# A change to a kernel

A Trainium2 kernel in raw Bass. Each change is traced through the code before it is run; then its result is given, and at the end why.

## The inputs

From the reference program:

~~~python
D_MODEL = 1024
BATCH = 1
SEQ = 512
DEPTH = 2
GRID_W = 64
CTX_LEN = 256
N_EVEN = (DEPTH + 1) // 2
N_ODD = DEPTH // 2
N_MOD = 6
ATT_WIDTH = D_MODEL // 2
HY_WIDTH = D_MODEL - ATT_WIDTH
ATT_V_DIM = 128
ATT_HEADS = ATT_WIDTH // ATT_V_DIM
ATT_QK_DIM = ATT_V_DIM // 2
Q_COLS = ATT_HEADS * 2 * ATT_QK_DIM
K_COLS = ATT_HEADS * 2 * ATT_QK_DIM
V_COLS = ATT_HEADS * ATT_V_DIM
KV_START = Q_COLS
HY_START = Q_COLS + K_COLS + V_COLS
HY_COLS = 3 * HY_WIDTH
IN_COLS = HY_START + HY_COLS
Q_BLOCK = 128
ROPE_BASE = 10000.0
HY_POS_EMB = 33
HY_FILTER_HIDDEN = 64
HY_SHORT_CONV = 3
HY_DECAY_TARGET = 1e-2
HY_FAST_DECAY_PCT = 0.3
HY_SLOW_DECAY_PCT = 1.5
HY_FILTER_STD = 0.005
POOL_WINDOWS = (2, 4, 8, 16)
POOL_GROUPS = len(POOL_WINDOWS)
POOL_GROUP_DIM = D_MODEL // POOL_GROUPS
D_FF = 4 * D_MODEL
NORM_EPS = 1e-6
SUBLN_EPS = 1e-5
LRU_WIDTH = D_MODEL
LRU_BLOCKS = 8
LRU_BLOCK_W = LRU_WIDTH // LRU_BLOCKS
CONV_W = 4
LRU_C = 8.0
MLA_HEADS = 8
QK_NOPE = 128
QK_ROPE = 64
def setup_inputs(seed=0):
    out = dict(first_inputs(seed))
    for name, value in second_inputs(seed + 1).items():
        if name != "x":
            out[name + "_2"] = value
    return out
def setup_inputs(seed=0):
    import zlib
    import numpy as np
    out = dict(_drawn_inputs(seed))
    spreads = {}
    factors = {'norm1_g': 3.292,
     'mix_b_out': 6.543,
     'lam_q1': 7.462,
     'lam_k1': 3.005,
     'lam_q2': 8.0,
     'lam_k2': 6.724,
     'subln_g': 5.003,
     'hy_conv_b': 8.0,
     'hy_pos_b1': 8.0,
     'hy_freq1': 8.0,
     'hy_pos_b2': 7.807,
     'hy_freq2': 8.0,
     'pool_scale': 4.847,
     'conv_b_2': 4.994,
     'lru_ba_2': 47.095,
     'lru_bx_2': 21.934,
     'q_norm_g_2': 8.0,
     'kv_norm_g_2': 8.0,
     'final_norm_g_2': 26.456}
    for name, (base, spread) in spreads.items():
        noise = np.random.default_rng([zlib.crc32(name.encode()), seed]).standard_normal(out[name].shape)
        drawn = base * np.exp(spread * noise) if base else spread * noise
        out[name] = jnp.asarray(drawn.astype(out[name].dtype))
    for name, factor in factors.items():
        out[name] = (out[name] * factor).astype(out[name].dtype)
    return out
~~~

## The kernel

This version passes the check below. Parts that the changes do not touch are left out, as marked.

~~~python
import math
import numpy as np
import concourse.bass as bass
from concourse import mybir
D, T, C = 1024, 512, 256
P = 128
KD = D // P
FF = 4 * D
F2 = -(-8 * D // (3 * 256)) * 256
SLOT = 2048
ADA_COLS = 384
ADA_N = 6 * D // ADA_COLS
ADA_DEEP = 4
CTX_ADA_N = -(-2 * D // ADA_COLS)
# ... lines 15 to 51 left out
        self.first, self.pairs, self.ada = first, pairs, ada
class Stage:
    def __init__(self, index, name, slots, kt, mt):
        self.index, self.name, self.slots, self.kt, self.mt = index, name, slots, kt, mt
# ... lines 56 to 58 left out
def make_stages():
# ... lines 60 to 62 left out
        st.slot0, st.evac0, st.staged0 = slot, evac, staged
# ... lines 64 to 68 left out
    for layer, first in ((1, 5), (2, 9), (3, 18)):
        for i in range(4):
            layer_of[first + i] = layer
    steps = ADA_N
    for st in stages:
        layer = layer_of.get(st.index)
        if layer is None or layer_of.get(st.index - 1) != layer:
            c = 0
        left = ADA_N - c if layer else 0
# ... lines 78 to 81 left out
        for first, pairs in [(0, 0), (1, 0), (2, (st.slots - 2) // 2)] + [(s, 0) for s in range(2 + (st.slots - 2) // 2 * 2, st.slots)]:
            if not pairs:
                ada = (layer, c, steps) if first == 1 and left else None
                n = 1 if ada else 0
                st.parts.append(Part(first, 0, ada))
            else:
                n = min(pairs, left)
                if n:
                    st.parts.append(Part(first, n, (layer, c, steps)))
                if pairs - n:
                    st.parts.append(Part(first + 2 * n, pairs - n, None))
            c, steps, left = c + n, steps + n, left - n
    assert steps == 4 * ADA_N
# ... lines 95 to 97 left out
        self.sem = ctx.enter_context(nc.semaphore(name))
        self.step, self.raised, self.seen, self.shift = step, 0, {}, {}
    def next(self, me, n=1):
        self.seen[me.name] = self.seen.get(me.name, 0) + n
        return self.seen[me.name] * self.step
class Engine:
# ... lines 104 to 114 left out
    def repeat(self, rounds, body):
        before = self.done.raised
        with self.e.Fori(0, rounds) as i:
            if self.per:
                self.done.shift[self.name] = i * self.per
            body(i)
        self.done.shift.pop(self.name, None)
        per = self.done.raised - before
        assert per == (self.per or 0), (self.name, per, self.per)
        self.done.raised += per * (rounds - 1)
        self.last = (self.done, self.done.raised)
def plus(i, per, count):
    return count if i is None else i * per + count
def pick(ap, index, i, per):
    if i is None:
        return ap[:, index, :]
    return ap[:, bass.ds(i * per + index, 1), :].rearrange("p a t -> p (a t)")
def build(nc, a, out):
# ... lines 133 to 137 left out
    with ctx:
        base0 = (nc.sbuf_base + 31) // 32 * 32
        total = (nc.sbuf_bytes_remaining - 64) // 4
        ctx.enter_context(nc.sbuf_tensor("slab", [P, total], f32))
        cursor = [base0]
        def place(name, shape, dt=f32, at=None):
            size = 4 * int(np.prod(shape[1:]))
            where = cursor[0] if at is None else at
            if at is None:
                cursor[0] += (size + 31) // 32 * 32
                assert cursor[0] <= base0 + 4 * total, (name, cursor[0])
# ... lines 149 to 152 left out
        raw = place("w_raw", [P, 2, SLOT])
# ... lines 154 to 160 left out
        ada_w = place("ada_w", [P, 2, 4 * ADA_COLS])
        extra = place("extra", [P, 6, T], at=ada_at)
# ... lines 163 to 169 left out
        acc = place("ada_acc", [P, ADA_COLS])
        vec = place("vec", [P, VEC_N])
        mods = place("mods", [P, 2, 48])
        modc = place("mods_ctx", [P, 3 * CTX_ADA_N])
        sc = place("sig_c", [P, 16])
        sc2 = place("silu_c", [P, 8, 2])
# ... lines 176 to 181 left out
        hid_h = place("hidden_hi", [P, 16, T], f32r, at=big_at)
        hid_l = place("hidden_lo", [P, 16, T], f32r, at=big_at + 4 * 16 * T)
        ch = place("ctx_hi", [P, KD, C], f32r, at=small_at)
        cl = place("ctx_lo", [P, KD, C], f32r, at=small_at + 4 * KD * C)
# ... lines 186 to 191 left out
        ps = ctx.enter_context(nc.psum_tensor("psum", [P, 8, T], f32))
        def B(i, n=T):
            return ps[:, i, 0:n]
# ... lines 195 to 197 left out
        def S(name, step=1):
            if name not in signals:
                signals[name] = Signal(nc, ctx, name, step)
            return signals[name]
        def L(name):
            return S(name, 16)
        w_loaded = [L("w_loaded0"), L("w_loaded1")]
        w_split = S("w_split")
        slot_done = S("slot_done")
        evacuated = S("evacuated")
# ... lines 208 to 213 stand in the diff
        mixed, mlp1, mlp2 = stages[0:5], stages[5:9], stages[9:13]
        hybrid = [stages[13:22], stages[22:31]]
# ... lines 216 to 219 left out
        steps1 = [(hd, q) for hd in range(HEADS1) for q in range(T // P)]
        def rows1(n):
# ... lines 222 to 227 stand in the diff
        def _(eng):
            me = engines["sync"]
# ... lines 230 to 247 stand in the diff
                    eng.dma_start(ada_w[:, half, :], src).then_inc(ada_loaded[half].sem, 16)
            def load_slot(st, s, i):
                g = st.slot0 + s
                if g >= 2:
                    eng.wait_ge(w_split.sem, plus(i, 2, g - 1))
                w = a["w%d" % st.index]
                src = w[s, :, :] if i is None else w[bass.ds(i * 2 + s, 1), :, :].rearrange("a p n -> p (a n)")
                eng.dma_start(raw[:, g % 2, 0:st.floats], src).then_inc(w_loaded[g % 2].sem, 16)
            def load_stage(st):
                for part in st.parts:
                    if not part.pairs:
                        load_slot(st, part.first, None)
# ... lines 260 to 262 left out
                    with eng.Fori(0, part.pairs) as i:
                        load_slot(st, part.first, i)
                        load_slot(st, part.first + 1, i)
# ... lines 266 to 270 left out
            for n in range(2):
                load_first_ada(n)
# ... lines 273 to 287 stand in the diff
            load(small[0:33, 6, 0:64], a["pos_w1"], "filter_loaded")
            load(extra[0:33, 0, :], a["pos_z"], "filter_loaded")
            load(small[0:64, 6, 64:128], a["pos_w2"], "filter_loaded")
            load(small[0:64, 4:6, :], a["pos_w3"].rearrange("p (a n) -> p a n", a=2), "filter_loaded")
# ... lines 292 to 297 stand in the diff
            eng.wait_ge(slot_done.sem, stages[9].slot0)
            load(big[:, 8:12, :], a["pool_inv"].rearrange("g p t -> p g t"), "pool_loaded")
            load(big[:, 12:16, :], a["pool_w"].rearrange("p (a n) -> p a n", a=4), "pool_loaded")
            for st in mlp2:
                load_stage(st)
            for l in range(2):
# ... lines 304 to 310 stand in the diff
                for pair in range(HEADS2 // 2):
                    if pair:
# ... lines 313 to 325 left out
            eng.wait_ge(L("stored").sem, 16 * (KD))
        @block.gpsimd
        def _(eng):
# ... lines 329 to 332 left out
            def split(st, s, i):
                g, n = st.slot0 + s, st.floats
                r = g % 2
                eng.wait_ge(w_loaded[r].sem, plus(i, 16, 16 * (g // 2 + 1)))
                if g >= 2:
                    eng.wait_ge(slot_done.sem, plus(i, 2, g - 1))
                eng.tensor_tensor(wh[:, r, 0:n], raw[:, r, 0:n], zero[:, 0:1].broadcast_to([P, n]), ALU.add).then_inc(me.done.sem, 1)
                eng.wait_ge(me.done.sem, plus(i, 2, g + 2))
                eng.tensor_tensor(wl[:, r, 0:n], raw[:, r, 0:n], wh[:, r, 0:n].bitcast(f32),
                                  ALU.subtract).then_inc(w_split.sem, 1)
            for st in stages:
                for part in st.parts:
                    if not part.pairs:
                        split(st, part.first, None)
                        continue
                    with eng.Fori(0, part.pairs) as i:
                        split(st, part.first, i)
                        split(st, part.first + 1, i)
        @block.tensor
        def _(eng):
            me = engines["tensor"]
            me.e = eng
            mm = nc.tensor.matmul
            freed = {}
            def three(o, w_h, w_l, x_h, x_l, first, last):
                mm(o, w_h, x_h, start=first, stop=False)
                mm(o, w_h, x_l, start=False, stop=False)
                return mm(o, w_l, x_h, start=False, stop=last)
            def slot(st, s, i, x_h, x_l, wait_k=None):
                g = st.slot0 + s
                r = g % 2
                eng.wait_ge(w_split.sem, plus(i, 2, g + 1))
                if g >= 2:
                    eng.wait_ge(evacuated.sem, plus(i, 2 * st.outs, freed[g - 2]))
                freed[g] = st.evac0 + (s + 1) * st.outs
                if st.name == "v":
                    for o in range(KEYS1 // P):
                        dst = ps[:, 2 * r + (0, 1, 4)[o // 2], (o % 2) * 256:(o % 2) * 256 + 256]
# ... lines 371 to 388 left out
            def ada_columns(n, i=None):
                eng.wait_ge(acc_ready.sem, plus(i, 1, n + 1 - ADA_N))
                for j in range(3):
# ... lines 392 to 410 stand in the diff
                        slot(st, part.first, None, x_h, x_l, next_k if part.first == 0 and first_waits else None)
                        if part.ada:
                            ada_columns(part.ada[2])
                        continue
                    with eng.Fori(0, part.pairs) as i:
                        slot(st, part.first, i, x_h, x_l)
                        slot(st, part.first + 1, i, x_h, x_l)
                        if part.ada:
                            ada_columns(part.ada[2], i)
                    for s in range(part.first + 2 * part.pairs - 2, part.first + 2 * part.pairs):
                        freed[st.slot0 + s] = st.evac0 + (s + 1) * st.outs
# ... lines 422 to 427 left out
            def square_sums(tiles, n=T):
                for k in range(tiles):
                    eng.wait_ge(S("sq_ready").sem, S("sq_ready").next(me))
                    ins = mm(B(6, n), ones[:], sq[:, k % 2, 0:n], start=k == 0, stop=k == tiles - 1)
                    if k < tiles - 1:
                        me.count(ins.then_inc(S("sq_used").sem, 1), S("sq_used"))
                me.count(ins.then_inc(S("ssq_ready").sem, 1), S("ssq_ready"))
            eng.wait_ge(S("consts_ready").sem, S("consts_ready").next(me))
# ... lines 436 to 446 stand in the diff
            products(mixed[1], xh, xl)
            products(mixed[2], xh, xl, False)
            products(mixed[3], xh, xl, False)
            def scores1(n):
                hd, q = steps1[n]
                for c in range(2):
                    eng.wait_ge(S("exp1").sem, max(0, 2 * (n - 1) + c + 1))
                    r = slice(64 * c, 64 * c + 64)
                    mm(ps[:, 2 * c, :], big[r, hd, q * P:(q + 1) * P], KT1[r, hd, 0:T], start=True, stop=True)
                    me.count(mm(ps[:, 2 * c + 1, 0:C], big[r, hd, q * P:(q + 1) * P],
                                           KT1[r, hd, T:KEYS1], start=True, stop=True).then_inc(S("scores1").sem, 1), S("scores1"))
            eng.wait_ge(S("proj1_ready").sem, S("proj1_ready").next(me))
            scores1(0)
            for n, (hd, q) in enumerate(steps1):
# ... lines 461 to 463 left out
                eng.wait_ge(S("turned1").sem, max(0, n))
                for j in range(KEYS1 // P):
# ... lines 466 to 471 stand in the diff
                    for j in range(KEYS1 // P):
                        ins = mm(B(6), big[:, 10 + j, hd * P:(hd + 1) * P], small[:, j, :], start=j == 0, stop=j == 5)
                    me.count(ins.then_inc(S("values1").sem, 1), S("values1"))
                    eng.wait_ge(S("osq1").sem, S("osq1").next(me))
                    me.count(mm(B(7), ones[:], sq[:, 0, :], start=True, stop=True).then_inc(S("osum1").sem, 1), S("osum1"))
            eng.wait_ge(L("filter_loaded").sem, L("filter_loaded").next(me, 5))
            eng.wait_ge(S("head1").sem, HEADS1)
            me.count(mm(ps[0:64, 0, :], small[0:33, 6, 0:64], extra[0:33, 0, :], start=True, stop=True).then_inc(S("pos_out").sem, 1), S("pos_out"))
            eng.wait_ge(S("sines").sem, S("sines").next(me))
            me.count(mm(ps[0:64, 1, :], small[0:64, 6, 64:128], extra[0:64, 1, :], start=True, stop=True).then_inc(S("pos_out").sem, 1), S("pos_out"))
            eng.wait_ge(S("sines").sem, S("sines").next(me))
            for t in range(4):
                eng.wait_ge(S("taps_used").sem, max(0, t - 1))
                for half in range(2):
                    ins = mm(B(2 + 2 * (t % 2) + half), extra[0:64, 2, t * P:(t + 1) * P], small[0:64, 4 + half, :],
                             start=True, stop=True)
                me.count(ins.then_inc(S("taps").sem, 1), S("taps"))
            for j in range(4):
                eng.wait_ge(S("u_turned").sem, max(0, j - 1))
                for t in range(4):
                    ins = nc.tensor.transpose(ps[:, 6 + j % 2, t * P:(t + 1) * P], big[:, 20 + j, t * P:(t + 1) * P], ident[:])
                me.count(ins.then_inc(S("u_turns").sem, 1), S("u_turns"))
            eng.wait_ge(L("dft_loaded").sem, L("dft_loaded").next(me, 2))
            eng.wait_ge(S("taps_used").sem, 4)
            eng.wait_ge(S("u_turned").sem, 4)
            for t in range(4):
                ins = mm(ps[0:1, 6, :], big[:, 4 + t, 0:1], big[:, 8 + t, :], start=t == 0, stop=t == 3)
            me.count(ins.then_inc(S("nyquist").sem, 1), S("nyquist"))
            for n in range(16):
                which, part, f = n // 8, n // 4 % 2, n % 4
                eng.wait_ge(S("spectrum_out").sem, max(0, n - 3))
                for t in range(4):
                    src = small[:, t, :] if which else big[:, 8 + 4 * part + t, :]
                    ins = mm(B(n % 4), big[:, 4 * part + t, f * P:(f + 1) * P], src, start=t == 0, stop=t == 3)
                me.count(ins.then_inc(S("spectrum").sem, 1), S("spectrum"))
            eng.wait_ge(L("dft_back_loaded").sem, L("dft_back_loaded").next(me))
            for f in range(4):
                eng.wait_ge(S("product_ready").sem, S("product_ready").next(me))
                for j in range(4):
                    mm(B(4 + j), big[:, 8 + f, j * P:(j + 1) * P], big[:, f, :], start=f == 0, stop=False)
                    ins = mm(B(4 + j), big[:, 12 + f, j * P:(j + 1) * P], small[:, 4 + f, :], start=False, stop=f == 3)
                    if f == 3:
                        me.count(ins.then_inc(S("conv_out").sem, 1), S("conv_out"))
            products(mixed[4], xh, xl)
# ... lines 516 to 518 left out
            eng.wait_ge(L("pool_loaded").sem, L("pool_loaded").next(me, 2))
            for n in range(KD):
# ... lines 521 to 523 left out
                for k in range(2):
                    at = (2 * g + k) * 256 + m * P
                    ins = mm(B(4 + n % 2), big[:, 12 + at // T, at % T:at % T + P], big[:, 2 * g + k, :],
# ... lines 527 to 531 left out
            for l in range(2):
                square_sums(KD)
                products(hybrid[l][0], xh, xl)
                eng.wait_ge(L("lru_loaded").sem, L("lru_loaded").next(me))
                gates = [(st, s) for st in hybrid[l][1:4] for s in range(st.slots)]
                for n, (st, s) in enumerate(gates):
                    if n >= 2:
# ... lines 539 to 541 left out
                        mm(B(4), LRU_W[:, t, :], big[:, t, :], start=True, stop=True)
                        me.count(mm(B(5), LRU_W[:, 8 + t, :], big[:, t, :], start=True, stop=True).then_inc(S("gates_out").sem, 1), S("gates_out"))
# ... lines 544 to 547 left out
                for pair in range(HEADS2 // 2):
                    eng.wait_ge(L("proj_loaded").sem, L("proj_loaded").next(me, 2))
# ... lines 550 to 552 left out
                    for o in range(9):
                        eng.wait_ge(S("proj_evacuated").sem, max(0, evac + o - 3 if o >= 4 else evac))
                        if o < 3:
                            for k in range(2):
                                ins = mm(B(o % 4), big[:, 16 + k, o * P:(o + 1) * P], big[:, 24 + k, :],
                                         start=k == 0, stop=k == 1)
                        elif o < 5:
                            ins = mm(B(o % 4), big[:, 18, (o - 3) * P:(o - 2) * P], big[:, 26, :], start=True, stop=True)
                        else:
                            t = o - 5
                            ins = mm(B(o % 4, 256), big[:, 26, t * P:(t + 1) * P], big[:, 18, 256:512], start=True, stop=True)
# ... lines 564 to 567 left out
                    def scores2(n):
                        hd, q = (n % 8) // 4, n % 4
                        keys = (q + 1) * P
                        eng.wait_ge(S("exp2").sem, max(0, n - 1))
                        r = slice(64 * hd, 64 * hd + 64)
                        mm(B(4 + n % 2, keys), big[:, 19 + hd, q * P:keys], big[:, 22 + hd, 0:keys], start=True, stop=False)
                        me.count(mm(B(4 + n % 2, keys), big[r, 21, q * P:keys], big[r, 27, 0:keys],
                                               start=False, stop=True).then_inc(S("scores2").sem, 1), S("scores2"))
                    scores2(n0)
                    for n in range(n0, n0 + 8):
                        hd, q = (n % 8) // 4, n % 4
# ... lines 579 to 582 left out
                        for j in range(q + 1):
                            ins = nc.tensor.transpose(ps[:, 6, j * P:(j + 1) * P],
                                                      big[:, 30 + n % 2, j * P:(j + 1) * P], ident[:])
                        me.count(ins.then_inc(S("turns2").sem, 1), S("turns2"))
                        if q == 3:
                            eng.wait_ge(S("turned2").sem, n + 1)
                            eng.wait_ge(S("head2").sem, max(0, n // 4))
                            for j in range(4):
                                ins = mm(ps[:, 7, j * P:T], V2[:, j, hd * P:(hd + 1) * P], extra[:, j, j * P:T],
# ... lines 592 to 598 left out
        def _(eng):
# ... lines 600 to 619 left out
            def evacuate(st, part, fn):
                def one(j, i):
                    g = st.slot0 + part.first + j
                    eng.wait_ge(slot_done.sem, plus(i, 2, g + 1))
                    for o in range(st.outs):
                        q = st.staged0 + (part.first + j) * st.outs + o
                        if st.staged and q >= 2:
                            eng.wait_ge(staging_used.sem, plus(i, 2 * st.outs, q - 1))
                        fn(part.first + j, o, g % 2, staging[:, q % 2, :]).then_inc(evacuated.sem, 1)
# ... lines 629 to 647 left out
            eng.wait_ge(L("vec_loaded").sem, L("vec_loaded").next(me))
# ... lines 649 to 656 left out
            me.count(act(lame, ps[:, 7, 0:2], ACT.Exp).then_inc(S("lam_exp").sem, 1), S("lam_exp"))
            eng.wait_ge(*me.own())
            eng.wait_ge(L("x_loaded").sem, L("x_loaded").next(me))
            norm_root([h[:, k, :] for k in range(KD)], T, D, eps6)
            norm_his(T, [xh[:, k, :] for k in range(KD)], mods[:, 0, 0:8])
            eng.wait_ge(L("ctx_loaded").sem, L("ctx_loaded").next(me))
# ... lines 663 to 677 left out
                        eng.wait_ge(S("turns1").sem, max(0, n - 1))
# ... lines 679 to 687 left out
            for n, (hd, q) in enumerate(steps1):
                if n + 1 < len(steps1):
                    exps1(n + 1)
                eng.wait_ge(S("turns1").sem, n + 1)
                if q == 0:
                    eng.wait_ge(S("values1").sem, max(0, hd))
                me.count(act(small[:, 0:6, q * P:(q + 1) * P],
                                        ps[:, 4:6, :].rearrange("p a t -> p (a t)")[:, 0:KEYS1].rearrange("p (j t) -> p j t", t=P),
                                        ACT.Copy).then_inc(S("turned1").sem, 1), S("turned1"))
                eng.wait_ge(*me.own())
                if q == T // P - 1:
                    eng.wait_ge(S("values1").sem, max(0, hd + 1))
# ... lines 700 to 717 left out
            me.count(act(sq[0:1, 0, :], ps[0:1, 6, :], ACT.Copy, scale=V("dft_scale", p=1)).then_inc(S("nyquist_read").sem, 1), S("nyquist_read"))
# ... lines 719 to 831 left out
        def _(eng):
# ... lines 833 to 862 left out
            def rope(dst, src, cos, sin, free=None):
                me.count(v.stream_shuffle(t1[:], src, [(j + 16) % 32 for j in range(32)]).then_inc(me.done.sem, 1), me.done)
                eng.wait_ge(*me.own())
                me.count(v.tensor_tensor(sq[:, 1, :], src, cos, ALU.mult).then_inc(me.done.sem, 1), me.done)
# ... lines 867 to 888 left out
            def staged(st, s, o, i, fn):
                q = st.staged0 + s * st.outs + o
                eng.wait_ge(evacuated.sem, plus(i, 2 * st.outs, st.evac0 + s * st.outs + o + 1))
                fn(staging[:, q % 2, :], q)
                if i is None:
                    eng.wait_ge(staging_used.sem, q + 1)
            def used(ins, q, i=None, st=None, wait=False):
                ins.then_inc(staging_used.sem, 1)
                me.last = (staging_used, q + 1)
                if wait:
                    eng.wait_ge(staging_used.sem, plus(i, 2 * st.outs if st else 0, q + 1))
            def ada_products(layer, n, i=None):
                s = sc2[:, :, 0] if layer < 2 else V("c_2", 0, 8)
                for half in range(2):
                    eng.wait_ge(ada_loaded[half].sem, plus(i, 16, 16 * (n + 1 - ADA_N)))
                    for k in range(4):
                        w = ada_w[:, half, k * ADA_COLS:(k + 1) * ADA_COLS]
                        kk = 4 * half + k
                        if kk == 0:
                            ins = v.tensor_scalar(acc[:], w, s[:, 0:1], None, ALU.mult)
                        else:
                            ins = v.scalar_tensor_tensor(acc[:], w, s[:, kk:kk + 1], acc[:], ALU.mult, ALU.add)
                        if kk == 7:
                            ins.then_inc(acc_ready.sem, 1)
# ... lines 913 to 923 stand in the diff
                    dst, bias = mods[:, layer % 2, 3 * c:3 * c + 3], vec[:, b0:b0 + 3]
                else:
                    dst = mods[:, layer % 2, bass.ds(i * 3 + 3 * c, 3)]
                    bias = vec[:, bass.ds(i * 3 + b0, 3)]
# ... lines 928 to 934 stand in the diff
                    if part.ada:
                        ada_products(part.ada[0], part.ada[2], i)
                    for s in slots:
                        body(s, i)
                    if part.ada:
                        ada_store(*part.ada, i)
                if not part.pairs:
                    whole(None, [part.first])
                    return
                me.per = per * 2 + (6 if part.ada else 0)
                me.repeat(part.pairs, lambda i: whole(i, [part.first, part.first + 1]))
                me.per = None
            def mlp(section, gate):
                for st in section:
# ... lines 949 to 951 left out
                    for part in st.parts:
                        def body(s, i):
                            if st.kt == KD:
                                k = s * (2 if st.name == "up" else 1)
                                eng.wait_ge(x_ready.sem, x0 + k) if i is None else \
                                    eng.wait_ge(x_ready.sem, plus(i, 4 if st.name == "up" else 2, x0 + k))
                            if st.name == "up":
                                for o in range(2):
                                    k = 2 * s + o
                                    def fn(x, q):
                                        if o:
                                            eng.wait_ge(x_ready.sem, plus(i, 4, x0 + k))
# ... lines 964 to 969 left out
                            elif st.name == "gateup":
                                q = st.staged0 + 2 * s
                                eng.wait_ge(evacuated.sem, plus(i, 4, st.evac0 + 2 * s + 2))
# ... lines 973 to 983 left out
            def mods_column(gate, s, i):
                buf, col = gate
                if i is None:
                    return mods[:, buf, col + s:col + s + 1]
                return mods[:, buf, bass.ds(i * 2 + col + s, 1)]
            def add_out(st, gate):
                buf, col = gate
                for part in st.parts:
                    for o in range(2):
                        m = 2 * part.first + o
                        staged(st, part.first, o, None, lambda x, q: used(
                            v.scalar_tensor_tensor(h[:, m, :], x, mods[:, buf, col + m:col + m + 1], h[:, m, :],
                                                   ALU.mult, ALU.add), q))
            def gains(dst, scale, g=None):
                if g is None:
# ... lines 999 to 1013 left out
            eng.wait_ge(L("vec_loaded").sem, L("vec_loaded").next(me))
# ... lines 1015 to 1018 left out
            me.count(v.tensor_tensor(sc2[:, :, 0], sc[:, 0:8], V("c", 0, 8), ALU.mult).then_inc(me.done.sem, 1), me.done)
            eng.wait_ge(*me.own())
            me.count(v.tensor_tensor(sc2[:, :, 1], sc[:, 8:16], V("c_ctx", 0, 8), ALU.mult).then_inc(S("silu_ready").sem, 1), S("silu_ready"))
# ... lines 1022 to 1029 stand in the diff
            me.count(v.tensor_tensor(sp[:, 1, :], sp[:, 2, :], ap, ALU.max).then_inc(S("sp_abs").sem, 1), S("sp_abs"))
            eng.wait_ge(*me.own())
            eng.wait_ge(S("sp_exp").sem, S("sp_exp").next(me))
# ... lines 1033 to 1071 left out
            eng.wait_ge(L("rope1_loaded").sem, L("rope1_loaded").next(me))
            eng.wait_ge(L("vbias_loaded").sem, L("vbias_loaded").next(me))
            for s in range(2):
                for o in range(2):
                    staged(mixed[0], s, o, None, lambda x, q: used(rope(big[:, 2 * s + o, :], x, big[:, 28, :], big[:, 29, :]), q))
            for s in range(2):
                for o in range(4):
                    hd = 2 * s + o % 2
                    if o < 2:
                        staged(mixed[1], s, o, None, lambda x, q: used(rope(KT1[:, hd, 0:T], x, big[:, 28, :], big[:, 29, :]), q))
                    else:
                        staged(mixed[1], s, o, None, lambda x, q: used(v.tensor_copy(KT1[:, hd, T:KEYS1], x[:, 0:C]), q))
            for s in range(2):
                for o in range(6):
                    c = slice(s * 256, s * 256 + 256)
                    staged(mixed[2], s, o, None, lambda x, q: used(
                        v.tensor_tensor(big[:, 10 + o, c], x[:, 0:256], big[:, 30, c], ALU.add), q))
            for s in range(6):
                for o in range(2):
# ... lines 1091 to 1102 left out
                    staged(mixed[3], s, o, None, conv)
            me.count(v.tensor_copy(cols[:, 29:30], cols[:, 30:31]).then_inc(S("proj1_ready").sem, 1), S("proj1_ready"))
            eng.wait_ge(*me.own())
            def max1(n):
                for c in range(2):
                    at = 2 * (n % 2) + c
                    eng.wait_ge(S("scores1").sem, S("scores1").next(me))
                    me.count(v.reduce_max(rowmax[:, at:at + 1], ps[:, 2 * c:2 * c + 2, :].rearrange("p a t -> p (a t)")[:, 0:KEYS1], AX).then_inc(me.done.sem, 1), me.done)
                    eng.wait_ge(*me.own())
                    me.count(v.tensor_scalar(negmax[:, at:at + 1], rowmax[:, at:at + 1], -(64 ** -0.5), None, ALU.mult).then_inc(S("negmax1").sem, 1), S("negmax1"))
                    eng.wait_ge(*me.own())
            def combine1(n):
                at = 2 * (n % 2)
                eng.wait_ge(S("exp1").sem, S("exp1").next(me, 2))
                me.count(v.reciprocal(rsum[:, at:at + 2], sums[:, at:at + 2]).then_inc(me.done.sem, 1), me.done)
                eng.wait_ge(*me.own())
                me.count(v.tensor_tensor(rsum[:, at + 1:at + 2], rsum[:, at + 1:at + 2], neglam, ALU.mult).then_inc(me.done.sem, 1), me.done)
                eng.wait_ge(*me.own())
                me.count(v.tensor_scalar(rows1(n), rows1(n), rsum[:, at:at + 1], None, ALU.mult).then_inc(me.done.sem, 1), me.done)
                eng.wait_ge(*me.own())
                me.count(v.scalar_tensor_tensor(rows1(n), other1, rsum[:, at + 1:at + 2], rows1(n),
                                                            ALU.mult, ALU.add).then_inc(S("weights1").sem, 1), S("weights1"))
                eng.wait_ge(*me.own())
            max1(0)
            for n, (hd, q) in enumerate(steps1):
# ... lines 1128 to 1133 stand in the diff
                    eng.wait_ge(*me.own())
                    me.count(v.tensor_scalar(t1[:], t1[:], postg, None, ALU.mult).then_inc(S("root_used").sem, 1), S("root_used"))
                    eng.wait_ge(*me.own())
                    me.count(v.tensor_copy(xh[:, hd, :], t1[:]).then_inc(S("head1").sem, 1), S("head1"))
# ... lines 1138 to 1143 stand in the diff
                                        ALU.mult, ALU.add).then_inc(me.done.sem, 1), me.done)
                eng.wait_ge(*me.own())
                me.count(reduce_angle(extra[0:64, 3, :], extra[0:64, 4, :], 0, extra[0:64, 5, :]).then_inc(S("angles").sem, 1), S("angles"))
                eng.wait_ge(*me.own())
            eng.wait_ge(L("filter_loaded").sem, L("filter_loaded").next(me, 5))
# ... lines 1149 to 1192 left out
            add_out(mixed[4], (0, 16))
            eng.wait_ge(staging_used.sem, mlp1[0].staged0)
            gains(gain[:, :], mods[:, 0, 32:40], V("norm2_g0", 0, 8))
# ... lines 1196 to 1202 stand in the diff
            inverse_root()
            eng.wait_ge(L("pool_loaded").sem, L("pool_loaded").next(me, 2))
            Z = PAD
            for k in range(KD):
# ... lines 1207 to 1212 left out
                cur, nxt, half = row, 1, 0
# ... lines 1214 to 1236 left out
                eng.wait_ge(*me.own())
            gains(gain[:, :], mods[:, 1, 32:40], V("norm2_g1", 0, 8))
# ... lines 1239 to 1245 stand in the diff
                eng.wait_ge(*me.own())
            root_free()
            me.count(v.tensor_copy(cols[:, 29:30], cols[:, 30:31]).then_inc(S("h_scaled").sem, 1), S("h_scaled"))
            eng.wait_ge(*me.own())
# ... lines 1250 to 1256 stand in the diff
                    eng.wait_ge(L("pos2_loaded").sem, L("pos2_loaded").next(me))
                    me.count(v.tensor_copy(extra[:, 0, :], extra[:, 5, :].bitcast(i32)).then_inc(me.done.sem, 1), me.done)
# ... lines 1259 to 1334 left out
                eng.wait_ge(L("causal_loaded").sem, 16 * (1))
                for pair in range(HEADS2 // 2):
# ... lines 1337 to 1340 left out
                    def max2(n):
                        q, c = n % 4, n % 2
                        eng.wait_ge(S("scores2").sem, S("scores2").next(me))
                        diagonal = ps[:, 4 + n % 2, q * P:(q + 1) * P]
# ... lines 1345 to 1351 left out
                    for n in range(n0, n0 + 8):
                        hd, q, c = 2 * pair + (n % 8) // 4, n % 4, n % 2
# ... lines 1354 to 1361 left out
                        if q == 3:
                            eng.wait_ge(S("values2").sem, S("values2").next(me))
                            me.count(v.tensor_tensor(t1[:], B(7), big[:, 8 + hd, :], ALU.mult).then_inc(S("head2").sem, 1), S("head2"))
                            eng.wait_ge(*me.own())
                            me.count(v.tensor_tensor(t1[:], t1[:], big[:, hd, :], ALU.add).then_inc(me.done.sem, 1), me.done)
                            eng.wait_ge(*me.own())
                            split(xh[:, hd, :], xl[:, hd, :], t1[:])
# ... lines 1369 to 1383 left out
def columns(x):
# ... lines 1385 to 1388 left out
def layouts(i):
# ... lines 1390 to 1425 left out
        for half in range(2):
# ... lines 1427 to 1429 left out
    for n in range(2):
# ... lines 1431 to 1434 left out
        both = np.stack([gate.reshape(D, F2 // P, P), up.reshape(D, F2 // P, P)], 2).reshape(D, 2 * F2)
        for half in range(2):
# ... lines 1437 to 1471 left out
        .reshape(2, P, 384) for q in range(4)]) for n in range(2)]))
# ... lines 1473 to 1488 left out
~~~

## The check

Each version is built for the chip and then run in the instruction-level simulator with its race detector on. The run must end, and the outputs must be finite and agree with the reference within bounds. A version can fail by a data race, a semaphore race, a deadlock, NaN or inf, wrong values, a read of memory that it has not written, or a refusal by the build. The simulator fills memory that was never written with NaN and refuses most reads of bytes that still belong to an earlier tile.

## Change 1, to the kernel above

~~~diff
--- before.py
+++ after.py
@@ -208,6 +208,7 @@
         staging_used = S("staging_used")
         x_ready = S("x_ready")
         ada_loaded = [L("ada_loaded0"), L("ada_loaded1")]
+        late_loaded = L("late_ada_loaded")
         first_loaded = [L("first_loaded%d" % b) for b in range(ADA_DEEP)]
         first_w = big[:, 4:28, :].rearrange("p a t -> p (a t)").rearrange("p (b h n) -> p b h n", b=ADA_DEEP, h=2)
         ada_used, acc_ready, ada_cols = S("ada_used"), S("acc_ready"), S("ada_cols")
@@ -222,6 +223,8 @@
             e = big[:, 24:27, :] if n % 2 == 0 else extra[:, 0:3, :]
             return e.rearrange("p a t -> p (a t)")[:, 0:KEYS1]
         other1 = extra[:, 3:6, :].rearrange("p a t -> p (a t)")[:, 0:KEYS1]
+        late_after = [n for n in range(1, 15) if n % 3]
+        assert len(late_after) == ADA_N - CTX_ADA_N
         pads = small[:, 0:4, :].rearrange("p a t -> p (a t)")[:, 0:3 * (T + 2 * PAD)].rearrange("p (b n) -> p b n", b=3)
         block = ctx.enter_context(nc.Block())
         @block.sync
@@ -230,18 +233,20 @@
             me.e = eng
             def load(dst, src, sig):
                 me.count(eng.dma_start(dst, src).then_inc(L(sig).sem, 16), L(sig))
-            def load_first_ada(n, i=None):
+            def load_first_ada(n):
                 b = n % ADA_DEEP
                 if n >= ADA_DEEP:
-                    eng.wait_ge(ada_cols.sem, plus(i, ADA_DEEP, n - ADA_DEEP + 1))
+                    eng.wait_ge(ada_cols.sem, n - ADA_DEEP + 1)
                 for half in range(2):
-                    src = (a["ada0"][2 * n + half] if i is None else
-                           a["ada0"][bass.ds(i * (2 * ADA_DEEP) + (2 * n + half), 1)].rearrange("o p n -> (o p) n"))
-                    eng.dma_start(first_w[:, b, half, :], src).then_inc(first_loaded[b].sem, 16)
+                    eng.dma_start(first_w[:, b, half, :], a["ada0"][2 * n + half]).then_inc(first_loaded[b].sem, 16)
+            def load_late_ada(n):
+                eng.wait_ge(ada_cols.sem, n)
+                for half in range(2):
+                    eng.dma_start(raw[:, half, 0:4 * ADA_COLS], a["ada0"][2 * n + half]).then_inc(late_loaded.sem, 16)
             def load_ada(layer, c, n, i=None):
                 for half in range(2):
-                    if n:
-                        eng.wait_ge(ada_used.sem, plus(i, 2, 2 * n + half - 1))
+                    if True:
+                        eng.wait_ge(ada_used.sem, plus(i, 2, 2 * n + half - 1 - ADA_N))
                     w = a["ada%d" % layer]
                     at = 2 * c + half
                     src = w[at, :, :] if i is None else w[bass.ds(i * 2 + at, 1), :, :].rearrange("a p n -> p (a n)")
@@ -273,15 +278,15 @@
             load(h[:], a["xT"].rearrange("(k p) t -> p k t", p=P), "x_loaded")
             load(big[:, 0:4, :].rearrange("p a (b t) -> p (a b) t", t=C),
                  a["ctxT"].rearrange("(k p) t -> p k t", p=P), "ctx_loaded")
-            for n in range(2, ADA_DEEP):
+            for n in range(2, CTX_ADA_N):
                 load_first_ada(n)
-            with eng.Fori(0, ADA_N // ADA_DEEP - 1) as i:
-                for b in range(ADA_DEEP):
-                    load_first_ada(ADA_DEEP + b, i)
             load(big[:, 28:30, :], a["rope1"].rearrange("b p t -> p b t"), "rope1_loaded")
             load(big[:, 30, :], a["v_bias"], "vbias_loaded")
             for st in mixed[:4]:
                 load_stage(st)
+            eng.wait_ge(w_split.sem, mixed[4].slot0)
+            for n in range(CTX_ADA_N, ADA_N):
+                load_late_ada(n)
             eng.wait_ge(S("head1").sem, HEADS1)
             load(big[:, 0:4, :], a["dft_cos"].rearrange("(k p) t -> p k t", p=P), "dft_loaded")
             load(big[:, 4:8, :], a["dft_sin"].rearrange("(k p) t -> p k t", p=P), "dft_loaded")
@@ -292,6 +297,7 @@
             load(small[:, 0:4, :], a["decay"].rearrange("(k p) t -> p k t", p=P), "filter_loaded")
             eng.wait_ge(S("taps").sem, 4)
             load(small[:, 4:8, :], a["dft_sin_back"].rearrange("(k p) t -> p k t", p=P), "dft_back_loaded")
+            eng.wait_ge(ada_cols.sem, ADA_N)
             load_stage(mixed[4])
             for st in mlp1:
                 load_stage(st)
@@ -304,7 +310,7 @@
                 eng.wait_ge(slot_done.sem, hybrid[l][0].slot0)
                 load(small[:, 0:4, :], a["lru_w"][l].rearrange("p (a n) -> p a n", a=4), "lru_loaded")
                 if l == 0:
-                    eng.wait_ge(ada_used.sem, 6 * ADA_N)
+                    eng.wait_ge(ada_used.sem, 5 * ADA_N)
                     load(extra[:, 5, :].bitcast(i32), a["pos2"], "pos2_loaded")
                 for st in hybrid[l][:4]:
                     load_stage(st)
@@ -392,19 +398,25 @@
                     ins = mm(ps[:, 7, j:j + 1], acc[:, j * P:(j + 1) * P], ones[:, 0:1],
                              start=True, stop=True)
                 ins.then_inc(ada_cols.sem, 1)
-            def first_ada(n, i=None):
+            def first_ada(n):
                 if n:
-                    eng.wait_ge(ada_used.sem, plus(i, 2 * ADA_DEEP, 2 * n))
-                b = n % ADA_DEEP
-                eng.wait_ge(first_loaded[b].sem, plus(i, 32, 32 * (n // ADA_DEEP + 1)))
-                for half in range(2):
-                    for k in range(4):
-                        kk = 4 * half + k
-                        for t in range(3):
-                            at = k * ADA_COLS + t * P
-                            ins = mm(ps[:, 4 + t, 0:2], first_w[:, b, half, at:at + P], sc2[:, kk, :],
-                                     start=kk == 0, stop=kk == 7)
-                    ins.then_inc(ada_used.sem if half == 0 else ada_cols.sem, 1)
+                    eng.wait_ge(ada_used.sem, n)
+                eng.wait_ge(first_loaded[n % ADA_DEEP].sem, 32 * (n // ADA_DEEP + 1))
+                for kk in range(KD):
+                    for t in range(3):
+                        at = kk % 4 * ADA_COLS + t * P
+                        ins = mm(ps[:, 4 + t, 0:2], first_w[:, n % ADA_DEEP, kk // 4, at:at + P], sc2[:, kk, :],
+                                 start=kk == 0, stop=kk == KD - 1)
+                ins.then_inc(ada_cols.sem, 1)
+            def late_ada(n):
+                eng.wait_ge(ada_used.sem, n)
+                eng.wait_ge(late_loaded.sem, 32 * (n - CTX_ADA_N + 1))
+                for t in range(3):
+                    for kk in range(KD):
+                        at = kk % 4 * ADA_COLS + t * P
+                        ins = mm(ps[:, 5, 256 + 2 * t:258 + 2 * t], raw[:, kk // 4, at:at + P], sc2[:, kk, :],
+                                 start=kk == 0, stop=kk == KD - 1)
+                ins.then_inc(ada_cols.sem, 1)
             def products(st, x_h, x_l, first_waits=True):
                 for part in st.parts:
                     if not part.pairs:
@@ -436,11 +448,8 @@
             eng.wait_ge(L("ident_loaded").sem, L("ident_loaded").next(me))
             me.count(mm(ps[:, 7, 0:2], ones[0:64, :], lamp[0:64, :], start=True, stop=True).then_inc(S("lam_sums").sem, 1), S("lam_sums"))
             eng.wait_ge(S("silu_ready").sem, S("silu_ready").next(me))
-            for n in range(ADA_DEEP):
+            for n in range(CTX_ADA_N):
                 first_ada(n)
-            with eng.Fori(0, ADA_N // ADA_DEEP - 1) as i:
-                for b in range(ADA_DEEP):
-                    first_ada(ADA_DEEP + b, i)
             square_sums(KD)
             square_sums(KD, C)
             products(mixed[0], xh, xl)
@@ -466,6 +475,8 @@
                     ins = nc.tensor.transpose(ps[:, 4 + j // 4, (j % 4) * P:(j % 4 + 1) * P],
                                               rows1(n)[:, j * P:(j + 1) * P], ident[:])
                 me.count(ins.then_inc(S("turns1").sem, 1), S("turns1"))
+                if n in late_after:
+                    late_ada(CTX_ADA_N + late_after.index(n))
                 if q == T // P - 1:
                     eng.wait_ge(S("turned1").sem, n + 1)
                     eng.wait_ge(S("head1").sem, max(0, hd))
@@ -913,11 +924,11 @@
                             eng.wait_ge(acc_ready.sem, plus(i, 1, n + 1 - ADA_N))
                         elif kk == 3:
                             ins.then_inc(ada_used.sem, 1)
-                            eng.wait_ge(ada_used.sem, plus(i, 2, 2 * n + 1))
+                            eng.wait_ge(ada_used.sem, plus(i, 2, 2 * n + 1 - ADA_N))
                         else:
                             me.count(ins.then_inc(me.done.sem, 1), me.done)
                             eng.wait_ge(*me.own())
-            def ada_store(layer, c, n, i=None, both=False, first=False):
+            def ada_store(layer, c, n, i=None, both=False, late=False):
                 eng.wait_ge(ada_cols.sem, plus(i, 1, n + 1))
                 b0 = VEC["ada_b%d" % layer][0] + 3 * c
                 if i is None:
@@ -928,7 +939,8 @@
                 if both:
                     me.count(v.tensor_tensor(modc[:, 3 * c:3 * c + 3], ps[:, 4:7, 1], bias, ALU.add).then_inc(me.done.sem, 1), me.done)
                     eng.wait_ge(*me.own())
-                columns = ps[:, 4:7, 0] if both or first else ps[:, 7, 0:3]
+                columns = (ps[:, 4:7, 0] if both else ps[:, 5, 256:262].rearrange("p (t b) -> p t b", b=2)[:, :, 0] if late
+                           else ps[:, 7, 0:3])
                 v.tensor_tensor(dst, columns, bias, ALU.add).then_inc(ada_used.sem, 1)
             def part_loop(st, part, per, body):
                 def whole(i, slots):
@@ -1022,8 +1034,7 @@
             eng.wait_ge(*me.own())
             for c in range(CTX_ADA_N):
                 ada_store(0, c, c, both=True)
-            me.repeat(ADA_N - CTX_ADA_N, lambda i: ada_store(0, CTX_ADA_N, CTX_ADA_N, i, first=True))
-            eng.wait_ge(ada_used.sem, 2 * ADA_N)
+            eng.wait_ge(ada_used.sem, CTX_ADA_N)
             ap = V("ap0", 0, 16)
             me.count(v.tensor_scalar(sp[:, 2, :], ap, -1.0, None, ALU.mult).then_inc(me.done.sem, 1), me.done)
             eng.wait_ge(*me.own())
@@ -1128,6 +1139,9 @@
                 if n + 1 < len(steps1):
                     max1(n + 1)
                 combine1(n)
+                if n - 1 in late_after:
+                    c = CTX_ADA_N + late_after.index(n - 1)
+                    ada_store(0, c, c, late=True)
                 if q == T // P - 1:
                     inverse_root()
                     me.count(v.tensor_tensor(t1[:], B(6), rstd[:], ALU.mult).then_inc(me.done.sem, 1), me.done)
@@ -1138,6 +1152,7 @@
                     eng.wait_ge(*me.own())
                     me.count(v.tensor_tensor(xl[:, hd, :], t1[:], xh[:, hd, :].bitcast(f32), ALU.subtract).then_inc(x_ready.sem, 1), x_ready)
                     eng.wait_ge(*me.own())
+            eng.wait_ge(ada_used.sem, ADA_N)
             for n in range(2):
                 eng.wait_ge(S("pos_out").sem, S("pos_out").next(me))
                 me.count(v.tensor_scalar(extra[0:64, 4, :], ps[0:64, n, :], V("freq%d" % (n + 1), p=64), fb[0:64, n:n + 1],
@@ -1196,7 +1211,7 @@
             split_norm(h_tiles, T, gain, mods[:, 0, 24:32], x_hi, x_lo)
             mlp(mlp1, (0, 40))
             eng.wait_ge(staging_used.sem, mlp2[0].staged0)
-            eng.wait_ge(ada_used.sem, 4 * ADA_N)
+            eng.wait_ge(ada_used.sem, 3 * ADA_N)
             gains(gain[:, :], mods[:, 1, 8:16], V("norm1_g1", 0, 8))
             me.count(v.memset(pads[:, 0, :], 0.0).then_inc(me.done.sem, 1), me.done)
             eng.wait_ge(*me.own())
@@ -1239,7 +1254,7 @@
             split_norm(h_tiles, T, gain, mods[:, 1, 24:32], x_hi, x_lo)
             mlp(mlp2, (1, 40))
             eng.wait_ge(staging_used.sem, hybrid[0][0].staged0)
-            eng.wait_ge(ada_used.sem, 6 * ADA_N)
+            eng.wait_ge(ada_used.sem, 5 * ADA_N)
             inverse_root()
             for k in range(KD):
                 me.count(v.scalar_tensor_tensor(h[:, k, :], h[:, k, :], V("final_g", k), rstd[:], ALU.mult, ALU.mult).then_inc(me.done.sem, 1), me.done)
@@ -1250,7 +1265,7 @@
             for l in range(2):
                 if l:
                     eng.wait_ge(staging_used.sem, hybrid[1][0].staged0)
-                    eng.wait_ge(ada_used.sem, 8 * ADA_N)
+                    eng.wait_ge(ada_used.sem, 7 * ADA_N)
                 gains(gain[:, :], mods[:, l, 8:16])
                 split_norm(h_tiles, T, gain, mods[:, l, 0:8], x_hi, x_lo)
                 if l == 0:
~~~

### Trace

1. Inventory of the hunks, in order.
 - `late_loaded`: a new DMA semaphore.
 - `late_after` and its assert: the attention steps that carry a late modulation step.
 - Sync loaders: `load_first_ada` loses its loop form; `load_late_ada` writes `raw[:, half, 0:1536]`; `load_ada` subtracts `ADA_N` from its threshold.
 - Sync body: first steps run to `CTX_ADA_N`, late loads follow `mixed[:4]`, and there is a wait `ada_cols >= ADA_N` before `mixed[4]`. The pos2 threshold goes from 6 to 5 times `ADA_N`.
 - Tensor: `first_ada` raises only `ada_cols`; `late_ada` writes `ps[:, 5, 256:262]` and is called after `turns1`.
 - Vector: `ada_products` threshold, `ada_store(late=True)` reading bank 5, the removed repeat, a call after `combine1`, and thresholds 3, 5 and 7 times `ADA_N`.

2. Counts. `ADA_N` = 6144/384 = 16 and `CTX_ADA_N` = ceil(2048/384) = 6. `late_after` is 1, 2, 4, 5, 7, 8, 10, 11, 13, 14: ten entries, equal to 16 - 6. The assert holds.

3. Does `ada_used` add up? Layer 0 now raises it once per step, from `ada_store` only: 16. Each later layer raises it twice per step (kk == 3 and the store): 32. The totals are 16, 48, 80 and 112, that is 1, 3, 5 and 7 times 16, as the edited waits say. For n = 16, the wait after kk == 3 is 2*16 + 1 - 16 = 17, correct. `load_ada` for n = 16 waits 15 and 16; for n = 17 half 0 it waits 17, met by step 16's kk == 3. The replacement of `if n:` by `if True:` changes nothing, as n is at least 16 here.

4. First steps. n = 0..3 fill buffers 0..3. n = 4 waits `ada_cols >= 1` and n = 5 waits 2, so buffers 0 and 1 are refilled only after their matmuls finished. `first_loaded[n % 4]` is awaited at 32 and, for n = 4 and 5, at 64; both halves must land, and the next pair starts only after the first pair was consumed. `first_ada(n)` waits `ada_used >= n`, so store n-1 has read banks 4 to 6. In `first_ada` the three t groups lie in three different banks, so one `start` does not clear another group's bits.

5. Are the modulation columns there in time? Six steps write columns 0..17 of `mods[:, 0, :]`. The first norm takes shift `0:8`, and its scale would be 8..15; the left-out lines hold that read. Gate 16.. and 32..40 are read in `add_out(mixed[4], (0, 16))` and `gains(...mods[:, 0, 32:40]...)`, after `eng.wait_ge(ada_used.sem, ADA_N)`. This part closes.

6. Reuse of `raw`. `eng.wait_ge(w_split.sem, mixed[4].slot0)` waits until every split of the first four stages has read `raw`, since `w_split` rises on the last reader of each slot. Late load n waits `ada_cols >= n`: n = 6 at once, n = 7 after `late_ada(6)` finished, n = 15 after `late_ada(14)`. `mixed[4]` is loaded after `ada_cols >= 16`. The tensor waits `late_loaded >= 32*(n - 5)`: 32 for n = 6, 320 for n = 15. Columns 0..1535 are written before they are read. fp32 stationary slices of 128 columns and a moving `sc2` of two columns are legal operands.

7. Can it deadlock? Tensor at step 1 runs `late_ada(6)`, needing `ada_used >= 6`, already met. At step 2 `late_ada(7)` needs 7, raised by `ada_store(6)` in the vector's step 2, after `max1(3)` and `combine1(2)`. The deciding placement of `scores1(n + 1)` is in left-out lines 461-463; if it precedes the transposes, as the vector's `max1(n + 1)` before `combine1(n)` requires, no cycle appears. Middle: step 8 is `late_ada(11)`, needing `ada_store(10)`; that belongs to step 7 and is stored in vector step 8. Last: `late_ada(15)` at step 14 needs 15, from `ada_store(14)` in vector step 14, and is stored in vector step 15. Store calls precede `inverse_root()`. Sync blocks in its late loop, but the next loads it owes (DFT) wait for `head1` anyway. No cycle is found.

8. Accumulation in bank 5. `late_ada` has t outside and kk inside, so each group of eight matmuls closes before the next `start` clears the bank's bits. The transposes lie at columns 0..255 (j = 4, 5) and do not accumulate; clearing bits leaves data. Values are right in isolation. The late read `ps[:, 5, 256:262]` rearranged with step 2 takes columns 256, 258 and 260, matching the writes.

9. Who else touches bank 5 at that time? The transposes of step n go to `ps[:, 4 + j // 4, ...]`, banks 4 and 5, and raise `turns1`. The scalar engine then does `eng.wait_ge(S("turns1").sem, n + 1)` and reads `ps[:, 4:6, :]` flattened to `[:, 0:KEYS1]`, 768 columns: bank 4 whole and bank 5 columns 0..255, all 128 partitions. Directly after raising `turns1`, the tensor runs `if n in late_after: late_ada(...)`, which writes bank 5 columns 256..261, all 128 partitions.
 Is there a wait between them? `late_ada` waits on `ada_used >= n` and `late_loaded`. For n = 6 at step 1, `ada_used` has been 6 since the start and the load can land early. Neither depends on `turned1` of this step, and that is awaited only at the next step's transposes, or at q == 3. So 24 matmuls into bank 5 start just when the scalar engine is released to read bank 5. The columns are disjoint, but the Trainium skill's PSUM page says TensorE writing and ScalarE reading one bank in the same quadrant collide even at disjoint columns, and must be guarded by bank and quadrant.

10. A second place of the same kind. `ada_store(6)` in vector step 2 comes after `combine1(2)` has raised `weights1`, which appears to release the tensor's transposes of step 2 (the wait lies in the left-out lines). Those write bank 5 while the vector reads bank 5 columns 256..260. `ada_store` waits only for `ada_cols >= 7`, met in step 1. The scalar copy of step 2 may read the bank at the same time as well. Nothing printed orders these pairs.

11. Do other visible uses share a bank this way? Scores use banks 0..3 under `exp1`, values bank 6, osum bank 7, and `ada_columns` bank 7; the printed code otherwise keeps concurrent users in separate banks. The new code alone relies on disjoint columns.

12. Weighing. Counts, buffer reuse, thresholds and progress close as far as they are printed. The open fault is bank 5: tensor writes of `late_ada(6)` against the scalar copy of step 1, unordered, with the vector read as a further pair. The forecast is a PSUM bank conflict, reported as a race at the first late step. The remaining doubt is whether the detector judges by bank or by address; by address the version would likely pass.

Verdict before the run: it fails with a data race (chance of passing: 27 in 100).

### Result

The version failed with a data race.

~~~text
PsumBankConflict: PSUM bank conflict (core 0): Activation READ(psum) and the earlier PE WRITE(psum) both use PSUM bank 5, partitions 0-31, and nothing orders them: the earlier instruction is PE instruction #1059 and engine Activation is only synchronized with PE instructions through #1049.
Prior Instruction I-3180 :  PE Matmult out=[dt.float32@psum_set+2818:[[4096, 128], [1, 2]]] in=[dt.float32@silu_c_71_set+2:[[16, 128], [1, 2]], dt.float32@w_raw_52_set+512:[[4096, 128], [1, 128]]] start_tensor_calc=False stop_tensor_calc=False tile_size=(128, 128) tile_position=(0, 0) 
Current Instruction I-10897 : ACT Activation wait:S[turns1]>=2 out=[dt.float32@small_55_set+128:[[4096, 128], [512, 6], [1, 128]]] in=[dt.float32@psum_set+2048:[[4096, 128], [1, 768]], 0, 1, 0] func=ActivationFunctionType.Copy  update:S[turned1]++1
~~~

## Trying a fix

Step 9 found it: PE #1059 is a `late_ada` matmul into bank 5, against the Activation read at `turns1` >= 2, step 1's copy; PE is known through #1049. `late_ada` needs `turned1` >= n + 1. Step 10's read must precede `combine1`, hence `weights1`.

~~~diff
--- before.py
+++ after.py
@@ -477,4 +477,5 @@
                 me.count(ins.then_inc(S("turns1").sem, 1), S("turns1"))
                 if n in late_after:
+                    eng.wait_ge(S("turned1").sem, n + 1)
                     late_ada(CTX_ADA_N + late_after.index(n))
                 if q == T // P - 1:
@@ -1139,8 +1140,8 @@
                 if n + 1 < len(steps1):
                     max1(n + 1)
-                combine1(n)
                 if n - 1 in late_after:
                     c = CTX_ADA_N + late_after.index(n - 1)
                     ada_store(0, c, c, late=True)
+                combine1(n)
                 if q == T // P - 1:
                     inverse_root()
~~~

Bank 5 now passes from transposes to scalar copy, late matmuls, vector read, then the next transposes. That last link rests on a left-out wait, likely `weights1` >= n + 1. No cycle appears: the copy needs only step n's transposes and earlier scores, and the store only step n - 1's late matmuls. Totals of `ada_used` and `ada_cols` stay. A fault in left-out lines that the first one hid is the main risk. Chance of passing: 82 in 100.

The patched version passed the check.

The pass confirms the added `turned1` wait against the reported pair; the patched version was not run on a chip. No run tested moving the store alone, and its order rests on a left-out wait, likely on `weights1`. "Step 10's read must precede `combine1`" is too strong: a tensor wait on `ada_used` would also serve. "The copy needs only step n's transposes and earlier scores" leaves out that `exps1(n + 1)` stands before the copy in the scalar engine's order and that at q == 0 the copy also waits for `values1` >= hd. That count is raised by tensor work placed before step n's `late_ada`, so it closes no cycle. The patch cures the fault and gives up the overlap of the late matmuls with the scalar copy.

## Why change 1 failed

The rule is one of banks, not bytes: accesses by two different engines among TensorE, ScalarE and VectorE to one PSUM bank in one 32-partition quadrant, reads included, must be ordered by semaphores, even at disjoint columns. The Trainium skill's PSUM page gives it. Before the change the transposes and the scalar copy were kept apart by `turns1` one way and `turned1` the other.

A chip would be harmed whenever the accesses overlap in time: the page reports `PSUM_COLLISION` and wrong reads. That overlap on a chip is not run.

The trace in hindsight. Step 9 decided it, with the right bank, engines and pair. Recounted, its 24 matmuls and thresholds hold, as do the sums of steps 2, 3, 4, 6 and 7. Step 7 rested on the unseen place of `scores1(n + 1)`, and step 10 on the unseen wait before the transposes. The result settles the doubt of step 12, "whether the detector judges by bank or by address": by bank. Step 10's second conflict, the vector read of bank 5 against the next transposes, is likely real but was not reported. The patched version stores before `combine1`, which likely orders that pair, and the scalar copy behind it, through `weights1`.

To carry over. When a change parks a small matmul result in spare columns of a PSUM bank, list every other engine that reads or writes that bank in the same 32-partition quadrants, and find a semaphore wait, or a chain of them, that orders each pair; disjoint columns give no protection. When it moves to another bank, do the same for that bank's users.
